# A change to a kernel

A Trainium2 kernel in raw Bass. Each change is traced through the code before it is run; then its result is given, and at the end why.

## The inputs

From the reference program:

~~~python
D_MODEL = 1024
BATCH = 1
SEQ = 256
DEPTH = 1
M_HEADS = 4
M_HEAD_DIM = 128
M_WIDTH = M_HEADS * M_HEAD_DIM
M_CONV = 4
M_CHUNK = 64
A_HEADS = 8
A_HEAD_DIM = 64
A_WIDTH = A_HEADS * A_HEAD_DIM
MOBA_BLOCK = 256
MOBA_TOPK = 3
Q_BLOCK = 64
ROPE_THETA = 10000.0
D_FF = ((8 * D_MODEL + 3 * 256 - 1) // (3 * 256)) * 256
N_MOD = 6
IN_SPLITS = (M_WIDTH, M_WIDTH, M_WIDTH, M_WIDTH, M_HEADS, M_HEADS, A_WIDTH, A_WIDTH, A_WIDTH, D_MODEL, D_MODEL)
D_IN = 4 * M_WIDTH + 2 * M_HEADS + 3 * A_WIDTH + 2 * D_MODEL
F_GATE_OFFSET = 4 * M_WIDTH + M_HEADS
RMS_EPS = 1e-6
DEPTH_2 = 2
N_MEM = 256
EPS = 1e-6
A_WIDTH_2 = 512
CONV_WIDTH = 3
POOL_WINDOWS = (2, 4, 8, 16)
POOL_GROUP = 128
B_WIDTH = 512
C_HEADS = 8
C_LATENT = 128
C_HEAD_DIM = 64
IDX_HEADS = 8
IDX_DIM = 64
DSA_TOPK_MAX = 256
Q_BLOCK_2 = 128
REL_BUCKETS = 32
REL_MAX_DIST = 128
D_HEADS = 4
D_KEY = 128
D_VAL = 128
CHUNK = 64
X_HEADS = 4
X_HEAD_DIM = 256
N_KEYS = 128
N_EXPERTS = 16384
PEER_HEADS = 8
PEER_TOPK = 16
def setup_inputs(seed=0):
    out = dict(first_inputs(seed))
    for name, value in second_inputs(seed + 1).items():
        if name != "x":
            out[name + "_2"] = value
    return out
def setup_inputs(seed=0):
    import zlib
    import numpy as np
    out = dict(_drawn_inputs(seed))
    spreads = {}
    factors = {'norm1_g': 7.333,
     'norm2_g': 4.44,
     'conv_b': 8.0,
     'm_norm_g': 7.896,
     'even_pool_scale_2': 3.864,
     'odd_kv_norm_2': 8.0,
     'odd_hg_norm_2': 8.0,
     'mem_norm_2': 8.0,
     'xattn_norm_2': 8.0,
     'peer_norm_2': 5.382,
     'final_norm_2': 2.826}
    for name, (base, spread) in spreads.items():
        noise = np.random.default_rng([zlib.crc32(name.encode()), seed]).standard_normal(out[name].shape)
        drawn = base * np.exp(spread * noise) if base else spread * noise
        out[name] = jnp.asarray(drawn.astype(out[name].dtype))
    for name, factor in factors.items():
        out[name] = (out[name] * factor).astype(out[name].dtype)
    return out
~~~

## The kernel

This version passes the check below. Parts that the changes do not touch are left out, as marked.

~~~python
from contextlib import ExitStack
import numpy as np
import concourse.bass as bass
from concourse import mybir
ALU = mybir.AluOpType
ACT = mybir.ActivationFunctionType
AXX = mybir.AxisListType.X
F32 = mybir.dt.float32
U32 = mybir.dt.uint32
I32 = mybir.dt.int32
F32R = mybir.dt.float32r
P = 128
S = 256
NT = S // P
D = 1024
# ... lines 16 to 21 left out
AH, ADH, AW = 8, 64, 512
DFF = 2816
NF = DFF // P
CH, CR, CDH = 8, 128, 64
IH, IDH = 8, 64
TOPK = 64
BUCKETS, MAXDIST = 32, 128
HH, HK = 4, 128
XH, XDH = 4, 256
PH, NK, PK = 8, 128, 16
NE = NK * NK
SEL = PH * PK
# ... lines 34 to 39 stand in the diff
PE_SLOTS = [r for r in range(RING) if r not in VE_SLOTS]
PE_ROWS = len(PE_SLOTS)
STEPS = SEL // RING
COLS = {}
for _n, _w in (("c", 8), ("mod1_b", 16), ("norm1", 8), ("b_qk", 8), ("conv_w", 32), ("conv_b", 8), ("even_conv", 12), ("pool_scale", 4)):
    COLS[_n] = (sum(w for _, w in COLS.values()), _w)
NCOL = sum(w for _, w in COLS.values())
CONST = {}
for _n, _w in (("ident", P), ("flip", P), ("ones", P), ("causal", 2 * S), ("tri", P), ("freq", 32), ("iota", 16)):
    CONST[_n] = (sum(w for _, w in CONST.values()), _w)
# ... lines 50 to 60 left out
class Plan:
    def __init__(self):
        self.first, self.fills = {}, []
        self.marks, self.taken = 0, {"vector": 0, "scalar": 0}
    def add(self, stage, n=1, taker="vector", marks=None):
        self.first[stage] = len(self.fills), self.marks
        for i in range(n):
            self.taken[taker] += 1
            self.fills.append((self.marks + (i + 1 if marks is None else marks), taker, self.taken[taker]))
        self.marks += n if marks is None else marks
    def mark(self, stage, i=0):
        return self.fills[self.first[stage][0] + i][0]
    def bank(self, stage, i=0):
        return (self.first[stage][0] + i) % 8
    def before(self, stage, i=0):
        n = self.first[stage][0] + i - 8
        return self.fills[n][1:] if n >= 0 else None
    def took(self, stage, i=0):
        return self.fills[self.first[stage][0] + i][1:]
def head_of(slot):
    return slot // 4 * 4 + slot % 2 * 2 + slot // 2 % 2
def place_of(slot, size):
    h = head_of(slot)
# ... lines 84 to 95 left out
def make_plan():
# ... lines 97 to 100 left out
    p.add("z_qk", 4)
# ... lines 102 to 114 left out
    p.add("w_out", 4)
    p.add("T1", 4)
    for i in range(NF // 2):
        p.add(f"ff_g{i}", taker="scalar")
        p.add(f"ff_u{i}")
        if i == 4:
            p.add("T2", 4)
    p.add("down", 4, marks=6)
# ... lines 123 to 125 left out
    p.add("e_z", 8)
    p.add("e_pool", 2)
    p.add("e_out", 4)
    for l in range(2):
        if l:
            p.add("T7", 4)
            p.add("o_ckv")
            p.add("o_ik")
# ... lines 134 to 154 left out
            p.add("o_out", 4)
        p.add(f"T{5 + 3 * l}", 4)
        p.add(f"x_q{l}", 4)
# ... lines 158 to 160 left out
        p.add(f"x_o{l}", 4)
        p.add(f"T{6 + 3 * l}", 4)
        for n in range(PH // 2):
            p.add(f"p_q{l}{n}", 2, taker="scalar")
# ... lines 165 to 172 left out
def tiles_in_order():
    t = [("ada", i) for i in range(4)]
    t += [("z_qk", 1), ("z_qk", 3)] + [("z_n", 2 * i + 1) for i in range(5)]
# ... lines 176 to 178 left out
    t += [("w_out", 1), ("w_out", 3)] + [(f"ff_u{i}", 0) for i in range(NF // 2)]
    t += [("down", i) for i in range(6)] + [("x_k0", 1), ("x_k0", 3), ("x_v0", 1), ("x_v0", 3)]
    t += [("e_z", 2 * i + 1) for i in range(4)] + [("e_out", 1), ("e_out", 3)]
    for l in range(2):
        if l:
            t += [("o_ik", 0), ("o_hf", 1), ("o_hi", 1), ("o_hg", 1), ("o_hq", 1), ("o_iq", 1), ("o_ql", 1), ("o_ql", 3)]
            t += [("o_out", 1), ("o_out", 3)]
        t += [(f"x_q{l}", 1), (f"x_q{l}", 3)]
        t += [(f"x_o{l}", 1), (f"x_o{l}", 3)]
        t += [(f"p_q{l}{n}", 1) for n in range(PH // 2)]
# ... lines 189 to 191 left out
def is_split(stage, i):
    return not (stage.startswith(("ada", "down", "x_k", "x_v", "e_out")) or stage == "merge" and i % 8 == 7)
def build(nc, io):
    plan = make_plan()
    tiles = tiles_in_order()
    tile_no = {}
    for n, (stage, _) in enumerate(tiles):
        tile_no.setdefault(stage, n)
    with ExitStack() as ctx:
        def sb(name, shape, dt=F32):
            return ctx.enter_context(nc.sbuf_tensor(name, shape, dt))
        def sem(name):
            return ctx.enter_context(nc.semaphore(name))
        X = sb("X", [P, NT, D])
# ... lines 206 to 214 stand in the diff
        small = sb("small", [P, NSMALL])
        pos_i = sb("pos_i", [P, NT], I32)
        rel_sb = sb("rel_sb", [BUCKETS, 8])
        st = sb("st", [P, 640])
        arena = sb("arena", [P, 24576])
        banks = ctx.enter_context(nc.psum_tensor("banks", [P, 8, 512], F32))
        bias_scratch = nc.dram_tensor("bias_scratch", [8, 2 * S], F32).ap()
        def area(at, *shape):
            n = int(np.prod(shape))
            v = arena[:, at:at + n]
# ... lines 225 to 260 left out
        fT = area(8712, NF, S)
        silu_g = area(14344, 2, 512)
        memT = area(0, KD, S)
        e_z = area(2048, 16, S)
# ... lines 265 to 281 left out
        p_top = area(22784, PH, PK)
        p_eid = sb("p_eid", [P, NT, SEL], U32)
        p_idx = sb("p_idx", [P, 16, PK], U32)
        p_pos = sb("p_pos", [P, PH, PK], U32)
        p_bits = sb("p_bits", [P, 2, SEL], U32)
# ... lines 287 to 292 left out
        stage_idx = sb("stage_idx", [P, 2, HALF], U32)
# ... lines 294 to 319 left out
        o_mask = area(19216, NT, S)
        o_score = area(19728, NT, S)
        o_work = area(20240, NT, S)
        o_rel = area(20752, 2, 512)
        onehot = arena[0:BUCKETS, 22048:22560]
        rb_sb = arena[0:8, 22560:23072]
        c_rep = gain[:, 0, :].rearrange("p (k n) -> p k n", k=KD)
        x_kT1 = sb("x_kT1", [P, 8, S])
        x_kTs, x_vs = [area(12928, 8, S), x_kT1], [area(14976, NT, D), area(0, NT, D)]
        mem_in = area(15368, NT, D)
# ... lines 330 to 336 stand in the diff
        named = {}
        def S_(name):
            if name not in named:
                named[name] = sem(name)
            return named[name]
        class Steps:
            def __init__(self, eng, own, name):
                self.eng, self.own, self.name, self.count = eng, S_(own), name, {}
            def __call__(self, ins, signal=None):
                s = self.own if signal is None else S_(signal)
                self.count[id(s)] = self.count.get(id(s), 0) + 1
                ins.then_inc(s, 1)
                self.eng.wait_ge(s, self.count[id(s)])
            def overlap(self, ins):
                n = self.count[id(self.own)] = self.count.get(id(self.own), 0) + 1
                ins.then_inc(self.own, 1)
                if n > 1:
                    self.eng.wait_ge(self.own, n - 1)
            def all(self):
                self.eng.wait_ge(self.own, self.count[id(self.own)])
            def free(self, ins, stage, i=0, wait=True):
# ... lines 358 to 360 left out
                if wait:
                    self.eng.wait_ge(took[who], n)
        def filled(eng, stage, i=0):
            eng.wait_ge(pe_filled, plan.mark(stage, i))
            return banks[:, plan.bank(stage, i), :]
        def after(eng, stage, i=0):
            who, n = plan.took(stage, i)
            eng.wait_ge(took[who], n)
        used, n_signals = [], 0
        for n, (stage, i) in enumerate(tiles):
            if stage == "ada":
                used.append([("ada_summed", PARTS * n + part + 1) for part in range(PARTS)])
                continue
            last = plan.first["down"][1] + i + 1 if stage == "down" else plan.mark(stage, i)
            if stage == "merge" and i % 8 == 7:
                used.append([(None, last - 1)] * 2 + [(None, last)] * 2)
                continue
            with_signal = 1 if (stage, i) == ("down", 5) else PARTS - 1
            used.append([("part_used", n_signals + part + 1) if part < with_signal else (None, last) for part in range(PARTS)])
            n_signals += with_signal
        split = [n for n, (stage, i) in enumerate(tiles) if is_split(stage, i)]
        def wait_used(eng, n, part):
# ... lines 383 to 390 stand in the diff
            v_phases, u_phases = 2 * layer + phase // 2, 2 * layer + (phase + 1) // 2
            return (u_phases * SEL + v_phases * STEPS * len(VE_SLOTS), v_phases * STEPS * PE_ROWS)
        block = ctx.enter_context(nc.Block())
        @block.sync
# ... lines 395 to 409 stand in the diff
        @block.gpsimd
        def _(po):
            def row(dst, name, at=0, n=None):
                a, w = ROWS[name]
                n = n or w
                return po.dma_start(dst, io["rows"][0:1, a + at:a + at + n].to_broadcast([P, n]))
            po.dma_start(rel_sb[:], io["rel_bias"]).then_inc(S_("rel_in"), 16)
            po.dma_start(onehot, io["onehot"]).then_inc(S_("onehot_in"), 16)
            po.dma_start(pos_i[:], io["pos"]).then_inc(S_("pos_in"), 16)
            po.wait_ge(S_("ada_summed"), 3 * PARTS)
            po.dma_start(small[:], io["small"]).then_inc(S_("small_in"), 16)
            row(b_rows, "gate_b", 0, 8 + 5 * BLK).then_inc(S_("b_rows_in"), 16)
            after(po, "bias_rows")
            po.dma_start(bias_scratch, rb_sb).then_inc(S_("scratch_written"), 16)
            row(mod[:, 2:, :].rearrange("p a b -> p (a b)"), "ada_b", 2 * D, 4 * D).then_inc(S_("ada_b_rest_in"), 16)
            row(gain[:, 1, :], "norm", D, D).then_inc(S_("gain_in1"), 16)
            row(area(0, 2 * D), "b_g").then_inc(S_("b_g_in"), 16)
            lows = [0]
            def low(stage, i=None):
                first = tile_no[stage]
                count = sum(st == stage for st, _ in tiles) if i is None else 1
# ... lines 431 to 440 stand in the diff
            row(m_row, "m_norm").then_inc(S_("m_row_in"), 16)
            def load_gain(n):
                po.wait_ge(S_("h_ready"), NT * (n - 1))
                row(gain[:, n % 2, :], "norm", n * D, D).then_inc(S_(f"gain_in{n % 2}"), 16)
            po.wait_ge(pe_filled, plan.mark("ada11"))
            load_gain(2)
            for i in (0, 1, 3, 4):
                low("merge", i)
            low("w_out", 0)
            po.wait_ge(pe_filled, plan.mark("merge", 15))
            po.dma_start(mem_in, io["mem"].rearrange("b (t p) d -> p (b t) d", p=P)).then_inc(S_("mem_in"), 16)
            low("w_out", 1)
            low("ff_u0")
            load_gain(3)
            for i in range(1, NF // 2):
                low(f"ff_u{i}")
                if i == 5:
                    load_gain(4)
            po.wait_ge(pe_filled, plan.mark("down", 3))
            po.dma_start(e_inv.rearrange("p a b -> p (a b)"), io["pool_inv"]).then_inc(S_("inv_in"), 16)
            load_gain(5)
            load_gain(6)
            low("e_z")
            def load_keys(layer):
                po.wait_ge(pe_filled, plan.mark(f"x{layer}_s3"))
                po.dma_start(p_keys.rearrange("p a b -> p (a b)"), io["keys"][layer]).then_inc(S_("keys_in"), 16)
            def gathers(layer):
                for phase in range(2 * NT):
                    table = io[("u", "v")[phase % 2] + str(layer)]
# ... lines 470 to 472 left out
                    pairs = (NT * layer + t) * (PH // 2)
                    if phase % 2 == 0:
                        po.wait_ge(S_("eid_ready"), pairs + 1)
                    def half_step(i, half, first):
                        po.tensor_copy(stage_idx[:, half, :], p_eid[:, t, bass.ds(i * RING + HALF * half, HALF)])\
                            .then_inc(idx_staged, 1)
                        po.wait_ge(idx_staged, i * 2 + (2 * n + half + 1))
                        if not first:
                            po.sem_inc(S_("gather_turns"), 1)
                        for r in range(HALF):
                            po.indirect_dma_start(rows_u[:, half * HALF + r, :], None, table,
                                                  bass.IndirectOffsetOnAxis(ap=stage_idx[:, half, r:r + 1], axis=0))\
                                .then_inc(row_landed[half * HALF + r], 16)
                    for half in range(2):
                        if phase % 2:
                            po.wait_ge(rows_used["vector"], by_v - RING + HALF * (half + 1))
                        elif n:
                            po.wait_ge(rows_used["vector"], by_v - 2 + half + 1)
                            po.wait_ge(rows_used["tensor"], by_pe - PE_ROWS + PE_ROWS // 2 * (half + 1))
                        half_step(0, half, True)
                    if phase % 2 == 0:
                        po.wait_ge(S_("eid_ready"), pairs + PH // 2)
                    with po.Fori(1, STEPS) as i:
                        for half in range(2):
                            if phase % 2:
                                po.wait_ge(rows_used["tensor"], i * PE_ROWS + (by_pe - PE_ROWS + PE_ROWS // 2 * (half + 1)))
                                po.wait_ge(rows_used["vector"], i * 2 + (by_v - 2 + half + 1))
                            else:
                                po.wait_ge(rows_used["vector"], i * RING + (by_v - RING + HALF * (half + 1)))
                            half_step(i, half, False)
            def low_cross(layer):
                low(f"x_q{layer}")
                load_keys(layer)
                low(f"x_o{layer}")
                for n in range(PH // 2):
                    low(f"p_q{layer}{n}")
            low_cross(0)
            gathers(0)
            low("o_ik")
            load_gain(7)
            load_gain(8)
            after(po, "p_v01", 1)
            row(lb_row.rearrange("p a b -> p (a b)"), "gamma").then_inc(S_("odd_in"), 16)
            row(h_row, "hg_norm").then_inc(S_("odd_in"), 16)
            row(kv_row, "kv_norm").then_inc(S_("odd_in"), 16)
            po.dma_start(h_mask.rearrange("p a b -> p (a b)"), io["masks"]).then_inc(S_("odd_in"), 16)
            for name in ("hf", "hi", "hg", "hq", "iq", "ql"):
                low(f"o_{name}")
            po.wait_ge(S_("hgrn_done"), 1)
            po.wait_ge(S_("scratch_written"), 16)
            for t in range(NT):
                src = bass.AP(tensor=bias_scratch.tensor, offset=P * (1 - t), ap=[[1, P], [2 * S, 8], [1, S]])
                po.dma_start(hankel[:, t, :].rearrange("p (h s) -> p h s", h=8), src).then_inc(S_("hankel_in"), 16)
            load_gain(9)
            low("o_out")
# ... lines 528 to 530 left out
        @block.tensor
        def _(pe):
            def claim(stage, i=0):
                b = plan.before(stage, i)
                if b:
                    pe.wait_ge(took[b[0]], b[1])
                return banks[:, plan.bank(stage, i), :]
            def raw(n, part):
                return wait_landed(pe, n, part).rearrange("p (k n) -> p k n", k=2)
            def product(n, fills, act):
# ... lines 541 to 548 stand in the diff
                    for (stage, i, blocks), bank in zip(fills, banks_):
                        start = part == 0
                        for out, columns, tokens, stationary in blocks:
                            for j in range(2):
                                for m, (w, a) in enumerate(pairs):
                                    x, y = w[:, j, columns], a[:, 2 * part + j, tokens]
                                    last = part == PARTS - 1 and (out, j, m) == (blocks[-1][0], 1, len(pairs) - 1)
                                    mm = pe.matmul(bank[:, out], x if stationary else y, y if stationary else x, start=start,
                                                   stop=last)
                                    start = False
                        if part == PARTS - 1:
                            mm.then_inc(pe_filled, 1)
                    if part < PARTS - 1:
# ... lines 562 to 582 left out
            def natural(stage, n_tiles, act=None, first=None, at=0):
                first = tile_no[stage] if first is None else first
                for n in range(n_tiles):
                    product(first + n, [(stage, at + 2 * n + t, [(slice(0, BLK), slice(0, BLK), cols_at(t * P, P), False)])
                                        for t in range(NT)], act)
            def attend(name, units, scores, n_keys, base, between={}):
# ... lines 589 to 593 left out
                for u, (p, t) in enumerate(units):
# ... lines 595 to 599 left out
                    if base is None:
# ... lines 601 to 610 left out
            def weighted(stage, i, t, heads, PT, values, width, n_keys, last, slot=lambda h: h):
                after(pe, last)
                bank = claim(stage, i)
                for j, h in enumerate(heads):
                    for s in range(n_keys(t)):
                        mm = pe.matmul(bank[:, j * width:(j + 1) * width], PT[:, slot(h), s, t * P:(t + 1) * P],
# ... lines 617 to 638 left out
            def ada(i):
                bank = claim(f"ada{i}")
                for part in range(PARTS):
                    w = raw(tile_no[f"ada{i}"], part)
                    for j in range(2):
                        k = 2 * part + j
                        mm = pe.matmul(bank, c_rep[:, k, :], w[:, j, :], start=(k == 0), stop=(k == KD - 1))
                    mm.then_inc(pe_filled if part == PARTS - 1 else S_("part_used"), 1)
# ... lines 647 to 652 left out
            for i in range(4):
                pe.wait_ge(S_("ada_summed"), PARTS * (i + 1))
# ... lines 655 to 659 left out
            transposed("z_qk", 2)
# ... lines 661 to 707 left out
            for t in range(NT):
                weighted("a_pv", t, t, range(AH), PT1, lambda h, s: Z[:, s, AV + h * ADH:AV + (h + 1) * ADH], ADH,
                         causal_keys, "a_t7", slot=head_of)
# ... lines 711 to 713 left out
            for c in range(2):
                n = tile_no["merge"] + 3 * c
                natural("merge", 2, first=n, at=8 * c)
# ... lines 717 to 726 left out
            natural("w_out", 2)
            norm_T(1)
            after(pe, "T1", 3)
            for i in range(NF // 2):
                product(tile_no[f"ff_u{i}"], [two_blocks(f"ff_g{i}", 0, 0), two_blocks(f"ff_u{i}", 0, 2 * P)], None)
                if i == 4:
                    norm_T(2)
            for i in range(4):
                claim("down", i)
            after(pe, f"ff_u{NF // 2 - 1}")
            for i in range(6):
                n_parts = min(PARTS, NF - PARTS * i)
                for part in range(n_parts):
                    k = PARTS * i + part
                    w = wait_landed(pe, tile_no["down"] + i, part)
                    for t in range(NT):
                        for c in range(2):
                            mm = pe.matmul(banks[:, plan.bank("down", 2 * c + t), :], fT[:, k, t * P:(t + 1) * P],
                                           w[:, c * BLK:(c + 1) * BLK], start=(k == 0), stop=(k == NF - 1))
                    mm.then_inc(pe_filled if part == n_parts - 1 else S_("part_used"), 1)
# ... lines 747 to 750 left out
            transposed("e_z", 4)
# ... lines 752 to 761 left out
            def odd():
                norm_T(7)
                after(pe, "T7", 3)
                product(tile_no["o_ik"], [
                    ("o_ckv", 0, [(cols_at(t * (P + 8), P + 8), slice(0, P + 8), cols_at(t * P, P), False) for t in range(NT)]),
                    ("o_ik", 0, [(slice(0, S), cols_at(P + 8, P), slice(0, S), True)])], None)
# ... lines 768 to 859 left out
                natural("o_out", 2)
            for l in range(2):
# ... lines 862 to 865 left out
                transposed(f"x_q{l}", 2)
                after(pe, f"x_q{l}", 3)
# ... lines 868 to 884 left out
                natural(f"x_o{l}", 2)
                norm_T(6 + 3 * l)
                after(pe, f"T{6 + 3 * l}", 3)
                for n in range(PH // 2):
                    transposed(f"p_q{l}{n}", 1)
                    if n == 0:
                        pe.wait_ge(S_("keys_in"), 16 * (l + 1))
                    after(pe, f"p_q{l}{n}", 1)
# ... lines 893 to 899 left out
                    transposed("x_k1", 2, memT)
                    natural("x_v1", 2, memT)
                for t in range(NT):
                    weighted_rows(l, t)
        @block.scalar
        def _(act):
            step = Steps(act, "scalar_step", "scalar")
            def rstd(n_heads, sums, out, width, signal=None):
                step(act.activation(out, sums, ACT.Ln, scale=1.0 / width, bias=eps_col))
                step(act.activation(out, out, ACT.Exp, scale=-0.5), signal)
            eps_col = stat(600, 1)
            highs = [0]
            def high(stage, half=None, i=0):
                n = tile_no[stage] + i
                for part in range(PARTS) if half is None else range(2 * half, 2 * half + 2):
# ... lines 915 to 923 stand in the diff
                    bank = filled(act, stage, i).rearrange("p (b t) -> p b t", b=4)
                    act.activation(HT_hi[:, 4 * g:4 * g + 4, t * P:(t + 1) * P], bank, ACT.Copy).then_inc(S_("hT_hi"), 1)
            def norm(n, src, ready):
                for t in range(NT):
                    ready(t)
                    at = n % 2 * NT + t
                    step(act.activation(H[:, t, :], src[:, t, :], ACT.Square, accum_out=stat(604 + at, 1)))
                    rstd(1, stat(604 + at, 1), stat(608 + at, 1), D, "rstd_ready")
            def attend(name, units, scale, PT, n_keys, base, sums):
                def probabilities(u):
# ... lines 934 to 945 left out
            def leave(name, u, p, t, PT, n_keys):
                bank = filled(act, f"{name}_t{u}")
                kt = n_keys(t)
                src = bank.rearrange("p (h s t) -> p h s t", h=2, s=NT)[:, :, 0:kt, :]
                step.free(act.activation(PT[:, 2 * p:2 * p + 2, 0:kt, t * P:(t + 1) * P], src, ACT.Copy),
                          f"{name}_t{u}")
            act.dma_start(cols[:], io["cols"]).then_inc(S_("cols_in"), 16)
            act.wait_ge(S_("cols_in"), 16)
            step(act.activation(stat(620, 8), named_cols(cols, COLS, "c"), ACT.Silu), "silu_c")
# ... lines 955 to 967 stand in the diff
            step(act.activation(qkT, qkT, ACT.Silu), "qk_ready")
            high("z_n", i=1)
            high("z_n", i=2)
            act.wait_ge(S_("angle_ready"), 1)
            step(act.activation(stat(128, 128), stat(128, 128), ACT.Sin), "sincos_ready")
            high("z_n", i=3)
            high("z_n", i=4)
            for t in range(NT):
                after(act, "z_n", 2 + t)
# ... lines 977 to 991 left out
            act.wait_ge(S_("hm_squares"), 1)
            rstd(MH, stat(96, 8), stat(104, 8), MDH, "hm_rstd")
            a_units = [(p, t) for p in range(4) for t in range(NT)]
            attend("a", a_units, ADH ** -0.5, PT1, lambda t: t + 1, 0, stat(272, NT, 8))
            high("merge")
            high("merge", i=1)
            for c in range(2):
                after(act, "merge", 8 * c + 3)
                step(act.activation(sg, sg, ACT.Sigmoid), "gate_ready")
                if c == 0:
                    high("merge", i=3)
                    high("merge", i=4)
            high("w_out")
            high_T("mg_T")
            high("w_out", i=1)
            high("ff_u0", 0)
            norm(1, X, lambda t: after(act, "w_out", 2 + t))
            high("ff_u0", 1)
            high_T("T1")
            for i in range(NF // 2):
                if i + 1 < NF // 2:
                    high(f"ff_u{i + 1}")
                bank = filled(act, f"ff_g{i}")
                if i >= 2:
                    after(act, f"ff_u{i - 2}")
                step.free(act.activation(silu_g[:, i % 2, :], bank, ACT.Silu), f"ff_g{i}")
                if i == 2:
                    act.wait_ge(S_("mem_in"), 16)
                    norm(2, mem_in, lambda t: None)
            norm(3, X, lambda t: after(act, "down", 2 + t))
            norm(4, X, lambda t: act.wait_ge(S_("h_ready"), 3 * NT + t + 1))
            high("e_z")
            high_T("T4")
            for i in range(1, 4):
                high("e_z", i=i)
            for l in range(2):
                if l:
                    high("o_ik")
                    norm(7, X, lambda t: after(act, f"p_v0{t}", 1))
                    high_T("T7")
                    high("o_hf")
                    high("o_hi")
                    for t in range(NT):
                        bank = filled(act, "o_hf", t)
                        step.free(act.activation(h_f[:, t, :], bank, ACT.Sigmoid), "o_hf", t)
                    high("o_hg")
                    act.wait_ge(S_("lb_diff"), 1)
                    step(act.activation(lb_row[:, 0, :], lb_row[:, 0, :], ACT.Exp))
                    step(act.activation(lb_row[:, 1, :], lb_row[:, 1, :], ACT.Exp), "lb_exp")
                    high("o_hq")
                    for t in range(NT):
                        after(act, "o_hg", t)
                        step(act.activation(h_g[:, t, :], h_g[:, t, :], ACT.Silu), "hg_ready")
                    act.wait_ge(S_("ckv_squares"), 1)
                    rstd(1, stat(288, 2), stat(290, 2), CR, "ckv_rstd")
                    high("o_iq")
# ... lines 1048 to 1050 left out
                    high("o_ql")
                    high("o_ql", i=1)
# ... lines 1053 to 1057 left out
                            step.free(act.activation(h_E[n % 2][:, 2 * i:2 * i + 2, :].rearrange("p a b -> p (a b)"), bank,
                                                     ACT.Exp), f"h_d{n}", i)
                    act.wait_ge(S_("yd_squares"), 1)
                    rstd(HH, stat(296, 8), stat(304, 8), P, "yd_rstd")
                    for u in range(8):
                        bank = filled(act, "idx", u)
                        if u >= 2:
                            act.wait_ge(S_("rel_used"), u - 1)
                        if u == 0:
                            act.wait_ge(S_("hgrn_done"), 1)
                        step.free(act.activation(o_rel[:, u % 2, :], bank, ACT.Relu, scale=IDH ** -0.5), "idx", u)
                    attend("o", [(p, t) for t in range(NT) for p in range(4)], 1.0, o_PT, lambda t: t + 1, 12,
                           stat(272, NT, 8))
                    high("o_out")
                    high_T("o_yT")
                    high("o_out", i=1)
                high(f"x_q{l}")
                norm(5 + 3 * l, X, lambda t: after(act, "o_out" if l else "e_out", 2 + t))
                high_T(f"T{5 + 3 * l}")
                high(f"x_q{l}", i=1)
                attend(f"x{l}", [(p, t) for p in range(2) for t in range(NT)], XDH ** -0.5, x_PT, lambda t: NT,
                       8 + 12 * l, stat(272, NT, 8))
                high(f"x_o{l}")
                high_T(f"x_oT{l}")
                high(f"x_o{l}", i=1)
                high(f"p_q{l}0", 0)
                norm(6 + 3 * l, X, lambda t: after(act, f"x_o{l}", 2 + t))
                high(f"p_q{l}0", 1)
                high_T(f"T{6 + 3 * l}")
                for n in range(PH // 2):
                    if n + 1 < PH // 2:
                        high(f"p_q{l}{n + 1}", 0)
                    for j in range(2):
                        bank = filled(act, f"p_q{l}{n}", j).rearrange("p (b t) -> p b t", b=2)
                        step.free(act.activation(p_qT[:, n % 2, 2 * j:2 * j + 2, :], bank, ACT.Copy), f"p_q{l}{n}", j)
                    if n + 1 < PH // 2:
                        high(f"p_q{l}{n + 1}", 1)
                    bank = filled(act, f"p_r{l}{n}").rearrange("p (b n) -> p b n", b=4)
                    step.free(act.activation(p_s1[:, 4 * n:4 * n + 4, :], bank, ACT.Copy), f"p_r{l}{n}")
                act.wait_ge(S_("top_ready"), NT * l + 1)
                step(act.activation(p_g[:, 0, :], p_g[:, 0, :], ACT.Exp), "top_exp")
                for t in range(NT):
                    act.wait_ge(S_("dots_ready"), NT * l + t + 1)
                    step(act.activation(p_act[:, t, :], p_act[:, t, :], ACT.Gelu_apprx_tanh), "gelu_ready")
                    act.wait_ge(S_("row_weights_ready"), NT * l + t + 1)
                    before = used_before(l, 2 * t + 1)[1]
                    def diagonals(i, first):
                        for j, r in enumerate(PE_SLOTS):
                            if not first:
                                act.wait_ge(rows_used["tensor"], i * PE_ROWS + (before - PE_ROWS + j + 1))
                            act.activation(diag[:, j, :], ident, ACT.Copy, scale=p_w[:, t, bass.ds(i * RING + r, 1)])\
                                .then_inc(S_("diag_ready"), 1)
# ... lines 1110 to 1117 left out
        def _(v):
# ... lines 1119 to 1125 left out
            def norm(n, src, g, shift=None, signal="h_ready", dst=H):
                for t in range(NT):
                    v.wait_ge(S_("rstd_ready"), NT * n + t + 1)
                    stt(dst[:, t, :], src[:, t, :], stat(608 + n % 2 * NT + t, 1), g, ALU.mult, ALU.mult,
                        signal if shift is None else None)
                    if shift is not None:
# ... lines 1132 to 1145 left out
            def split_T(stage):
                for i in range(4):
# ... lines 1148 to 1152 left out
                    step.free(v.tensor_tensor(HT_lo[p], bank, HT_hi[p].bitcast(F32), ALU.subtract), stage, i, wait=(i == 3))
            def take_blocks(stage, n, dst, scale=None, first=0):
                for i in range(first, first + n):
                    bank = filled(v, stage, i).rearrange("p (b t) -> p b t", b=2)
                    out = dst[:, 2 * i:2 * i + 2, :]
                    ins = v.tensor_copy(out, bank) if scale is None else v.tensor_scalar(out, bank, scale, None, ALU.mult)
                    step.free(ins, stage, i, wait=(i == first + n - 1))
            def softmax_max(name, units, mask, scale, between={}):
                for u, (p, t) in enumerate(units):
# ... lines 1162 to 1165 left out
                    if mask is None:
# ... lines 1167 to 1191 left out
            def add_to_x(stage, scale=None):
                for i in range(4):
# ... lines 1194 to 1196 left out
                    if scale is None:
# ... lines 1198 to 1237 left out
            for i in range(4):
# ... lines 1239 to 1242 left out
                step(v.tensor_tensor(HT_lo[p], h0T[p], HT_hi[p].bitcast(F32), ALU.subtract), "h0T_split")
# ... lines 1244 to 1251 left out
            for i in range(4):
                bank = filled(v, "z_qk", i)
                step(v.tensor_scalar(qk_raw[:, 2 * i, 3:], bank[:, 0:S], bq[:, 2 * i:2 * i + 1], None, ALU.add))
                step.free(v.tensor_scalar(qk_raw[:, 2 * i + 1, 3:], bank[:, S:2 * S], bq[:, 2 * i + 1:2 * i + 2], None,
                                          ALU.add), "z_qk", i)
# ... lines 1257 to 1284 left out
            ts(turns, turns, 12582912.0, ALU.subtract)
# ... lines 1286 to 1290 left out
            def rotate():
                v.wait_ge(S_("sincos_ready"), 1)
                for t in range(NT):
# ... lines 1294 to 1299 left out
                    tt(x1, tmp[0], tmp[1], ALU.subtract)
# ... lines 1301 to 1311 left out
            stt(lf, gates[:, :, 4:8], 0.0, absf, ALU.min, ALU.subtract, "logf_ready")
            bank = filled(v, "m_cum")
            step.free(v.tensor_copy(cum, bank[:, 0:8].rearrange("p (t g) -> p t g", t=NT)), "m_cum")
            tt(gcol, gates[:, :, 0:4], cum, ALU.subtract, "g_ready")
# ... lines 1316 to 1356 left out
            tt(floor, cum, negM, ALU.subtract, "m_stab_ready")
# ... lines 1358 to 1403 left out
            add_to_x("w_out", mod[:, 2, :])
            norm(1, X, mod[:, 4, :], mod[:, 3, :])
            split_T("T1")
            for i in range(NF // 2):
                after(v, f"ff_g{i}")
                bank = filled(v, f"ff_u{i}")
                f = fT[:, 2 * i:2 * i + 2, :].rearrange("p a b -> p (a b)")
                step.free(v.tensor_tensor(f, bank, silu_g[:, i % 2, :], ALU.mult), f"ff_u{i}")
# ... lines 1412 to 1415 left out
            add_to_x("down", mod[:, 5, :])
# ... lines 1417 to 1432 left out
            take_blocks("e_z", 2, e_z)
            step(v.tensor_copy(e_pv[:, :, 16:], e_z[:, 0:4, :]))
            v.wait_ge(S_("inv_in"), 16)
            for g in range(4):
# ... lines 1437 to 1444 left out
                tt(e_pool[:, g, :], e_pool[:, g, :], e_pv[:, g, 16:], ALU.subtract, "pooled_ready" if g == 3 else None)
            take_blocks("e_z", 4, e_z, first=2)
            ec = named_cols(cols, COLS, "even_conv")
            tt(e_cu[:, :, 2:], e_z[:, 8:12, :], e_z[:, 4:8, :], ALU.mult)
# ... lines 1449 to 1453 left out
            take_blocks("e_z", 2, e_z, first=6)
            tt(e_yT[:, 0:4, :], e_yT[:, 0:4, :], e_z[:, 12:16, :], ALU.mult)
# ... lines 1456 to 1466 left out
            def odd():
# ... lines 1468 to 1471 left out
                bank = filled(v, "o_ik")
                step.free(v.tensor_copy(o_ikT, bank[:, 0:S]), "o_ik")
# ... lines 1474 to 1476 left out
                tt(lb_row[:, 0, :], lb_row[:, 0, :], tmp, ALU.subtract)
                tt(lb_row[:, 1, :], lb_row[:, 1, :], tmp, ALU.subtract, "lb_diff")
# ... lines 1479 to 1574 left out
                add_to_x("o_out")
# ... lines 1576 to 1622 left out
            def top_exponents(t):
                g = p_g[:, t, :].rearrange("p (h k) -> p h k", h=PH)
                tt(g, p_top, p_top[:, :, 0:1].to_broadcast([P, PH, PK]), ALU.subtract, "top_ready")
            def row_softmax(l, t):
                g = p_g[:, t, :].rearrange("p (h k) -> p h k", h=PH)
# ... lines 1628 to 1630 left out
                tt(g, g, stat(616, 8).unsqueeze(2).to_broadcast([P, PH, PK]), ALU.mult)
# ... lines 1632 to 1661 left out
            def peer(l):
                norm(6 + 3 * l, X, gain_of(6 + 3 * l))
                split_T(f"T{6 + 3 * l}")
                for n in range(PH // 2):
# ... lines 1666 to 1676 left out
                after(v, f"p_r{l}{PH // 2 - 1}")
                for i in range(STEPS):
# ... lines 1679 to 1682 left out
                    elif i < 12 and i % 3 == 1:
                        candidates(h0, h1)
                        top_heads(h0, h1)
                    elif i < 12:
                        keys_of(1, h0, h1)
                    elif i == 12:
                        top_exponents(1)
                    elif i == 13 and l == 0:
# ... lines 1691 to 1697 left out
            for l in range(2):
# ... lines 1699 to 1702 left out
                take_blocks(f"x_q{l}", 4, x_qT)
# ... lines 1704 to 1708 left out
                add_to_x(f"x_o{l}")
                peer(l)
            norm(10, X, gain_of(10), signal="final_ready")
def constants():
# ... lines 1713 to 1724 left out
    half = ADH // 2
    put("freq", (f(10000.0) ** (-np.arange(half, dtype=f) / f(half)))[None])
# ... lines 1727 to 1744 left out
def lay_out(a):
# ... lines 1746 to 1761 left out
    t += cut(a["w_out"][0])
    for i in range(NF // 2):
        c = slice(2 * P * i, 2 * P * (i + 1))
        t.append(std(np.concatenate([a["w_gate"][0][:, c], a["w_up"][0][:, c]], 1)))
    down = np.concatenate([a["w_down"][0], np.zeros((2 * P, D), np.float32)], 0)
    t += [std(down[4 * P * i:4 * P * (i + 1)]) for i in range(6)]
# ... lines 1768 to 1770 left out
    for l in range(2):
        if l:
# ... lines 1773 to 1777 left out
            hq, hf, hi, hg = cut(wi[:, h0:h0 + 2048])
            t += [hf, hi, hg, hq] + cut(wi[:, iq0:iq0 + 512]) + cut(wi[:, 0:1024])
# ... lines 1780 to 1783 left out
    weights = np.stack(t)
# ... lines 1785 to 1799 left out
    return {"weights": weights, "cols": cols, "small": small, "rows": rows, "pos": pos, "rel_bias": a["rel_bias_2"],
            "x": a["x"], "mem": a["mem_2"], "keys": keys, "u0": a["peer_u_2"][0], "u1": a["peer_u_2"][1],
            "v0": a["peer_v_2"][0], "v1": a["peer_v_2"][1], **constants()}
def kernel(**inputs):
# ... lines 1804 to 1807 left out
    io = {n[3:]: nc.dram_tensor(n, x.shape, mybir.dt.from_np(x.dtype), kind="ExternalInput").ap() for n, x in arrays.items()}
    io["out"] = nc.dram_tensor("out_dram", (1, S, D), F32, kind="ExternalOutput").ap()
    build(nc, io)
    return run_bass_kernel_spmd(nc, [arrays], core_ids=[0]).results[0]["out_dram"]
~~~

## The check

Each version is built for the chip and then run in the instruction-level simulator with its race detector on. The run must end, and the outputs must be finite and agree with the reference within bounds. A version can fail by a data race, a semaphore race, a deadlock, NaN or inf, wrong values, a read of memory that it has not written, or a refusal by the build. The simulator fills memory that was never written with NaN and refuses most reads of bytes that still belong to an earlier tile. The race detector takes semaphore waits and drains, with what follows from them, as order. Queue order serves between TensorE's matmuls and transposes, except in the row-tile case below; on another engine it does not order a compute instruction's write after an earlier compute instruction's read, whatever the distance. It also counts as data races, when nothing orders them, two engines on one PSUM bank and 32-partition quadrant, reads included; two matmuls from different row tiles of one tiling mode into one bank and quadrant; and two Pool instructions in which different Q7 cores both read or both write the same 16 partitions, the cores being counted from each operand's start partition. A wait on an engine's compute instruction covers its earlier compute instructions. Most reads of SBUF or PSUM bytes last written under another tensor's name are refused, padding included.

## Change 1, to the kernel above

~~~diff
--- before.py
+++ after.py
@@ -34,6 +34,7 @@
 LEVELS = [128, 64, 32, 16, 8, 4, 2, 1]
 PARTS = 4
 PW = 4096 // PARTS
+RAW_RING, SPLIT_RING = 6, 3
 RING = 8
 HALF = RING // 2
 VE_SLOTS = [0, HALF]
@@ -206,9 +207,9 @@
         H = sb("H", [P, NT, D])
         HT_hi = sb("HT_hi", [P, KD, S], F32R)
         HT_lo = sb("HT_lo", [P, KD, S], F32R)
-        W = sb("W", [P, PARTS, PW])
-        W_hi = sb("W_hi", [P, PARTS, PW], F32R)
-        W_lo = sb("W_lo", [P, PARTS, PW], F32R)
+        W = sb("W", [P, RAW_RING, PW])
+        W_hi = sb("W_hi", [P, SPLIT_RING, PW], F32R)
+        W_lo = sb("W_lo", [P, SPLIT_RING, PW], F32R)
         gain = sb("gain", [P, 2, D])
         cols = sb("cols", [P, NCOL])
         const = sb("const", [P, NCONST])
@@ -330,7 +331,7 @@
         diag = area(2048, PE_ROWS, P)
         pe_filled = sem("pe_filled")
         took = {"vector": sem("vector_took"), "scalar": sem("scalar_took")}
-        part_landed = [sem(f"part_landed{i}") for i in range(PARTS)]
+        part_landed = [sem(f"part_landed{i}") for i in range(RAW_RING)]
         row_landed = [sem(f"row_landed{i}") for i in range(RING)]
         rows_used = {"vector": sem("rows_used_vector"), "tensor": sem("rows_used_tensor")}
         idx_staged = sem("idx_staged")
@@ -383,8 +384,9 @@
             name, count = used[n][part]
             eng.wait_ge(S_(name) if name else pe_filled, count)
         def wait_landed(eng, n, part):
-            eng.wait_ge(part_landed[part], 16 * (n + 1))
-            return W[:, part, :]
+            slot, turn = (PARTS * n + part) % RAW_RING, (PARTS * n + part) // RAW_RING
+            eng.wait_ge(part_landed[slot], 16 * (turn + 1))
+            return W[:, slot, :]
         def parts_before(n):
             return PARTS * split.index(n)
         def used_before(layer, phase):
@@ -395,15 +397,18 @@
         def _(sp):
             sp.dma_start(X[:], io["x"].rearrange("b (t p) d -> p (b t) d", p=P)).then_inc(S_("x_in"), 16)
             sp.dma_start(const[:], io["const"]).then_inc(S_("const_in"), 16)
-            for n in range(len(tiles)):
-                for part in range(PARTS):
-                    if n and n - 1 in split:
-                        sp.wait_ge(S_("lo_made"), parts_before(n - 1) + part + 1)
-                    elif n:
-                        wait_used(sp, n - 1, part)
-                    if n and tiles[n - 1] == ("down", 5):
-                        wait_landed(sp, n - 1, part)
-                    sp.dma_start(W[:, part, :], io["weights"][n][:, part * PW:(part + 1) * PW]).then_inc(part_landed[part], 16)
+            for m in range(PARTS * len(tiles)):
+                if m >= RAW_RING:
+                    n, part = divmod(m - RAW_RING, PARTS)
+                    if n in split:
+                        sp.wait_ge(S_("lo_made"), parts_before(n) + part + 1)
+                    else:
+                        wait_used(sp, n, part)
+                    if tiles[n] == ("down", 5):
+                        wait_landed(sp, n, part)
+                n, part = divmod(m, PARTS)
+                sp.dma_start(W[:, m % RAW_RING, :], io["weights"][n][:, part * PW:(part + 1) * PW])\
+                    .then_inc(part_landed[m % RAW_RING], 16)
             sp.wait_ge(S_("final_ready"), NT)
             sp.dma_start(io["out"].rearrange("b (t p) d -> p (b t) d", p=P), H[:]).then_inc(S_("out_written"), 16)
             sp.wait_ge(S_("out_written"), 16)
@@ -431,10 +436,11 @@
                 for n in range(first + (i or 0), first + (i or 0) + count):
                     assert parts_before(n) == lows[0]
                     for part in range(PARTS):
+                        slot = lows[0] % SPLIT_RING
                         lows[0] += 1
                         po.wait_ge(S_("hi_made"), lows[0])
-                        po.tensor_tensor(W_lo[:, part, :], W[:, part, :], W_hi[:, part, :].bitcast(F32), ALU.subtract)\
-                            .then_inc(S_("lo_made"), 1)
+                        po.tensor_tensor(W_lo[:, slot, :], W[:, (PARTS * n + part) % RAW_RING, :],
+                                         W_hi[:, slot, :].bitcast(F32), ALU.subtract).then_inc(S_("lo_made"), 1)
             low("z_qk")
             low("z_n")
             po.wait_ge(S_("m_row_free"), 1)
@@ -541,8 +547,9 @@
                 banks_ = [claim(stage, i) for stage, i, _ in fills]
                 for part in range(PARTS):
                     if act is None:
-                        pe.wait_ge(S_("lo_made"), parts_before(n) + part + 1)
-                        hi, lo = (w[:, part, :].rearrange("p (k n) -> p k n", k=2) for w in (W_hi, W_lo))
+                        q = parts_before(n) + part
+                        pe.wait_ge(S_("lo_made"), q + 1)
+                        hi, lo = (w[:, q % SPLIT_RING, :].rearrange("p (k n) -> p k n", k=2) for w in (W_hi, W_lo))
                         pairs = [(hi, HT_hi), (lo, HT_hi), (hi, HT_lo)]
                     else:
                         pairs = [(raw(n, part), act)]
@@ -915,9 +922,9 @@
                     q = highs[0]
                     assert q == parts_before(n) + part, (stage, i, part)
                     highs[0] += 1
-                    if q >= PARTS:
-                        wait_used(act, split[q // PARTS - 1], part)
-                    act.activation(W_hi[:, part, :], wait_landed(act, n, part), ACT.Copy).then_inc(S_("hi_made"), 1)
+                    if q >= SPLIT_RING:
+                        wait_used(act, split[(q - SPLIT_RING) // PARTS], (q - SPLIT_RING) % PARTS)
+                    act.activation(W_hi[:, q % SPLIT_RING, :], wait_landed(act, n, part), ACT.Copy).then_inc(S_("hi_made"), 1)
             def high_T(stage):
                 for i in range(4):
                     t, g = i // 2, i % 2
@@ -955,13 +962,15 @@
             act.wait_ge(S_("eps_set"), 1)
             act.wait_ge(S_("x_in"), 16)
             norm(0, X, lambda t: None)
-            high("z_qk")
             step.free(act.activation(stat(448, 2 * KD), filled(act, "ada")[:, 0:2 * KD], ACT.Copy), "ada")
             for i in range(4):
                 after(act, "T0", i)
                 t, g = i // 2, i % 2
                 p = (slice(None), slice(4 * g, 4 * g + 4), slice(t * P, (t + 1) * P))
                 act.activation(HT_hi[p], h0T[p], ACT.Copy).then_inc(S_("hT_hi"), 1)
+                if i == 0:
+                    high("z_qk", 0)
+            high("z_qk", 1)
             high("z_qk", i=1)
             high("z_n")
             act.wait_ge(S_("conv_ready"), 1)
~~~

### Trace

1. Hunks in order.
 - Constants: `RAW_RING, SPLIT_RING = 6, 3`.
 - Buffers: `W` goes from 4 to 6 slots of 1024 fp32 per partition; `W_hi` and `W_lo` go from 4 to 3.
 - `part_landed` goes from 4 to 6 semaphores.
 - `wait_landed`: the slot becomes (4n+part)%6 and the turn (4n+part)//6.
 - `sync`: one loop over pieces m; piece m waits for the release of piece m-6.
 - Pool `low`: `W_lo`/`W_hi` slot is `lows[0] % 3`, `W` slot is (4n+part)%6.
 - Tensor `product`: q = parts_before(n)+part, slot q%3.
 - Scalar `high`: `W_hi` slot q%3; from q=3 on it waits for piece q-3 to be used.
 - Scalar start: `high("z_qk")` is split into half 0 inside the T0 loop after i=0 and half 1 after the loop.

2. Space. Before: 3 x 4 x 4096 B = 49152 B per partition. After: 6 x 4096 + 2 x 3 x 4096 = 49152 B. Nothing grows. There are two more semaphores; the Trainium skill's overview gives 256 per NeuronCore, and the total is not printed, so this is only a small increase.

3. Raw ring: can two DMAs share a `part_landed` count? Pieces 0..5 go out with no wait, one per slot. Piece 6 goes to slot 0, turn 1, after divmod(0,4)=(0,0): `wait_used(sp, 0, 0)`, that is `ada_summed` >= 1. Piece 22 (slot 4, turn 3) waits for piece 16, tile 4 part 0, which is z_qk: `lo_made` >= 1. That increment follows the Pool read of `W`, and the Pool instruction waited `hi_made`, which follows the ScalarE read after its landing wait. So piece 16 has landed and both readers are finished before the slot is rewritten. The DMA page's rule of one semaphore per in-flight slot is kept.

4. Exception: tile ("down", 5) has n_parts = min(4, 22-20) = 2, so parts 2 and 3 are loaded but never read. `if tiles[n] == ("down", 5): wait_landed(sp, n, part)` makes SP wait for those landings, with the slot computed for the same piece. This closes for the DMA side.

5. Split ring hazards. `high` writes `W_hi` slot q%3 after piece q-3 is used: `wait_used(act, split[(q - SPLIT_RING) // PARTS], (q - SPLIT_RING) % PARTS)`. For q=3 that is split[0], part 0; for q=4 it is split[0], part 1; for q=7 it is split[1], part 0. The PE's use of q-3 came after `lo_made` >= q-2, so the Pool read of `W_hi` is also over. Pool writes `W_lo` slot q%3 after `hi_made` >= q+1, whose increment comes behind that same use. All three engines take slot q%3, because `low` and `high` assert q against `parts_before`. There is no overwrite race here.

6. Has the ring of 3 changed what a whole-tile `high` depends on? Before, the last piece of a tile, q=4k+3, waited for part 3 of tile k-1. Now it waits for q-3 = 4k, part 0 of the same tile k. So every call `high(stage)` with `half=None` holds ScalarE until the PE has consumed part 0 of that very tile. This is harmless only if the PE's part 0 needs nothing that ScalarE does later.

7. z_qk, the place the diff rearranges. T0 i=0 is copied, then parts 0 and 1 (q=0,1) need no split-ring wait. T0 copies 1..3 follow. Half 1 runs q=2 without a wait, and q=3 waits for z_qk part 0. By then all four `HT_hi` copies have been issued; VectorE makes `HT_lo` ("h0T_split") from them and Pool makes `W_lo` piece 0. The PE can proceed, so this closes.

8. z_qk i=1, z_n and merge. For these the activations were prepared earlier (h0T in `HT_hi`), so part 0 can be consumed while ScalarE waits, as far as printed. Several PE lines between z_qk and merge (661-707) are left out; nothing is claimed for them.

9. w_out. ScalarE order:
 `high("w_out")`
 `high_T("mg_T")`
 `high("w_out", i=1)`.
The first call does four parts; part 3 waits for use of w_out tile 0 part 0. On the PE, `natural("w_out", 2)` has `act=None`, so `pairs = [(hi, HT_hi), (lo, HT_hi), (hi, HT_lo)]`: its part 0 reads `HT_hi`, whose mg_T content is written by `high_T("mg_T")`, queued behind the blocked call. The PE's wait for mg_T is in left-out lines 717-726. If it is there, the cycle closes; if it were absent, the w_out matmuls would read old data, which the version before could not have tolerated.

10. ff_u0, where more lines are printed. ScalarE:
 `high("ff_u0", 0)`
 `norm(1, ...)`
 `high("ff_u0", 1)`
 `high_T("T1")`.
Half 1 is range(2,4): parts 2 and 3. Part 2, q=4k+2, waits for q-3 = 4k-1, the last part of w_out tile 1. Part 3 waits for split index k, part 0: ff_u0 itself. `used` gives it ("part_used", count), which only the PE's ff_u0 part 0 can bring about.

11. What does that PE part wait for? `norm_T(1)`, then `after(pe, "T1", 3)`, then `product(tile_no["ff_u0"], ...)`. T1 bank 3 is taken by VectorE `split_T("T1")`, whose last instruction subtracts `HT_hi[p].bitcast(F32)`. That operand is written by `high_T("T1")`, with `hT_hi` as its signal. The wait in `split_T` is in left-out lines 1148-1152, but the read itself forces such an order. ScalarE waits for PE, PE for VectorE, VectorE for ScalarE's next queue entry. The skill's PSUM page states that the ScalarE queue is strict FIFO, so `high_T` cannot pass the wait.

12. Could the `part_used` count be met early by another tile? Counts are assigned in tile order and raised by the PE in the same order; reaching this one takes ff_u0 part 0 itself. No escape.

13. The same shape recurs: `high("e_z")` before `high_T("T4")`, `high("o_ik")` before `norm(7)` and `high_T("T7")`, `high("o_out")` before `high_T("o_yT")`, `high(f"x_q{l}")` before `norm(5 + 3 * l)`, `high(f"x_o{l}")` before `high_T(f"x_oT{l}")`, and `high(f"p_q{l}0", 1)` before `high_T(f"T{6 + 3 * l}")`. In each, part 3 stands before the transposed activations that part 0 needs. Only z_qk was reordered.

14. Weighing. The raw ring, slots and space close. The reduced split ring makes ScalarE wait on itself through PE and VectorE, on every schedule, first at w_out (by the unseen mg_T wait) and otherwise at ff_u0. Nothing earlier in the printed code produces a race or wrong data. The forecast is a hang.

Verdict before the run: it deadlocks (chance of passing: 3 in 100).

### Result

The version deadlocked.

~~~text
DeadlockException: Deadlock detected!
simulate(): machine quiescent with 7 timeline(s) still parked — deadlock:
  Core 0: ACT waits for PE, PE waits for DVE, DVE waits for ACT.
  The program has branches, so an instruction said to be still to come may never run.
  Core 0: ACT is stuck at I-8978 (EventSemaphore, just before kernel.py:927): part_used (Sem124) is 57 and must be >= 58. PE I-3169 (Matmult, kernel.py:563) would add 1, but comes 13 instructions after I-3156, where PE is stuck; 174 more instructions would add to it.
  Core 0: PE is stuck at I-3156 (EventSemaphore, just before kernel.py:563): vector_took (Sem101) is 71 and must be >= 75. DVE I-11012 (TensorTensor, kernel.py:1162) would add 1, but DVE is stuck at it; 202 more instructions would add to it.
  Core 0: DVE is stuck at I-11012 (TensorTensor, kernel.py:1162): hT_hi (Sem169) is 4 and must be >= 5. ACT I-8981 (Activation, kernel.py:932) would add 1, but comes 2 instructions after I-8978, where ACT is stuck; 43 more instructions would add to it.
  Core 0: SP is stuck at I-267 (DMACopy, kernel.py:410): lo_made (Sem123) is 47 and must be >= 48. PL I-840 (TensorTensor, kernel.py:442) would add 1, but PL is stuck at it; 168 more instructions would add to it.
  Core 0: PL is stuck at I-840 (TensorTensor, kernel.py:442): hi_made (Sem136) is 47 and must be >= 48. ACT I-8979 (Activation, kernel.py:927) would add 1, but comes 1 instruction after I-8978, where ACT is stuck; 168 more instructions would add to it.
~~~

## Trying a fix

Step 9 found it: ACT waits at `part_used` 57 of 58, PE at `vector_took` 71 of 75, DVE at `hT_hi` 4 of 5. `hi_made` 47 puts ACT before piece 47, `w_out` tile 0 part 3. `SPLIT_RING` 3 needs half 1 behind each `high_T`.

~~~diff
--- before.py
+++ after.py
@@ -515,5 +515,4 @@
             low_cross(0)
             gathers(0)
-            low("o_ik")
             load_gain(7)
             load_gain(8)
@@ -523,5 +522,5 @@
             row(kv_row, "kv_norm").then_inc(S_("odd_in"), 16)
             po.dma_start(h_mask.rearrange("p a b -> p (a b)"), io["masks"]).then_inc(S_("odd_in"), 16)
-            for name in ("hf", "hi", "hg", "hq", "iq", "ql"):
+            for name in ("ik", "hf", "hi", "hg", "hq", "iq", "ql"):
                 low(f"o_{name}")
             po.wait_ge(S_("hgrn_done"), 1)
@@ -1011,18 +1010,21 @@
                     high("merge", i=3)
                     high("merge", i=4)
-            high("w_out")
+            high("w_out", 0)
             high_T("mg_T")
+            high("w_out", 1)
             high("w_out", i=1)
             high("ff_u0", 0)
             norm(1, X, lambda t: after(act, "w_out", 2 + t))
+            high_T("T1")
             high("ff_u0", 1)
-            high_T("T1")
             for i in range(NF // 2):
                 if i + 1 < NF // 2:
-                    high(f"ff_u{i + 1}")
+                    high(f"ff_u{i + 1}", 0)
                 bank = filled(act, f"ff_g{i}")
                 if i >= 2:
                     after(act, f"ff_u{i - 2}")
                 step.free(act.activation(silu_g[:, i % 2, :], bank, ACT.Silu), f"ff_g{i}")
+                if i + 1 < NF // 2:
+                    high(f"ff_u{i + 1}", 1)
                 if i == 2:
                     act.wait_ge(S_("mem_in"), 16)
@@ -1030,13 +1032,15 @@
             norm(3, X, lambda t: after(act, "down", 2 + t))
             norm(4, X, lambda t: act.wait_ge(S_("h_ready"), 3 * NT + t + 1))
-            high("e_z")
+            high("e_z", 0)
             high_T("T4")
+            high("e_z", 1)
             for i in range(1, 4):
                 high("e_z", i=i)
             for l in range(2):
                 if l:
-                    high("o_ik")
+                    high("o_ik", 0)
                     norm(7, X, lambda t: after(act, f"p_v0{t}", 1))
                     high_T("T7")
+                    high("o_ik", 1)
                     high("o_hf")
                     high("o_hi")
@@ -1078,20 +1082,23 @@
                     attend("o", [(p, t) for t in range(NT) for p in range(4)], 1.0, o_PT, lambda t: t + 1, 12,
                            stat(272, NT, 8))
-                    high("o_out")
+                    high("o_out", 0)
                     high_T("o_yT")
+                    high("o_out", 1)
                     high("o_out", i=1)
-                high(f"x_q{l}")
+                high(f"x_q{l}", 0)
                 norm(5 + 3 * l, X, lambda t: after(act, "o_out" if l else "e_out", 2 + t))
                 high_T(f"T{5 + 3 * l}")
+                high(f"x_q{l}", 1)
                 high(f"x_q{l}", i=1)
                 attend(f"x{l}", [(p, t) for p in range(2) for t in range(NT)], XDH ** -0.5, x_PT, lambda t: NT,
                        8 + 12 * l, stat(272, NT, 8))
-                high(f"x_o{l}")
+                high(f"x_o{l}", 0)
                 high_T(f"x_oT{l}")
+                high(f"x_o{l}", 1)
                 high(f"x_o{l}", i=1)
                 high(f"p_q{l}0", 0)
                 norm(6 + 3 * l, X, lambda t: after(act, f"x_o{l}", 2 + t))
+                high_T(f"T{6 + 3 * l}")
                 high(f"p_q{l}0", 1)
-                high_T(f"T{6 + 3 * l}")
                 for n in range(PH // 2):
                     if n + 1 < PH // 2:
~~~

Parts 0 and 1 wait only for the previous tile; half 1 now follows the ScalarE work its own part 0 needs, also around `norm_T(2)`. Pool's `low("o_ik")` would have blocked `load_gain(7)`, likely needed by `norm(7)`, so it moves behind that load. Piece order, slots and space stay. The remaining risk is the left-out PE order between `o_hf` and `o_ql`, where a similar cycle could hide. A pass is likely. Chance of passing: 82 in 100.

The patched version passed the check.

The run confirms that no deadlock remains with rings of six and three; the patched version was not run on a chip. The patch cures the fault. It gives up some overlap: part 2 could stay ahead of each `high_T`, and `low("o_ik")` now also follows the `odd_in` loads. The hunks at the `ff_u` loop and at `low("o_ik")` rest partly on left-out lines, and no run tested any hunk alone.

## Why change 1 failed

The code decides it: `if q >= SPLIT_RING:` makes piece q wait until the PE has used piece q-3. With PARTS = 4, part 3 of a tile (q = 4k+3) waits for part 0 (4k) of the same tile. At `w_out` the PE starts that part 0 only after VectorE's `split_T`, which waits for `high_T("mg_T")`, and ScalarE has that call queued behind the wait.

Before the change the split ring held four, so part 3 waited for part 3 of the previous split tile, and nothing closed the cycle.

Pool has a rule of its own: a whole-tile `low` now ends only after the PE has begun that tile, so a load that the tile's activations need has to be issued before it. No run showed that cycle.

A chip would hang too: these are plain semaphore waits, and the Trainium skill's PSUM page calls the ScalarE queue strict FIFO.

The trace in hindsight. Steps 6 and 9 decided it, and they hold. Step 9 placed the first hang at `w_out` but rested on the left-out PE wait for mg_T; the message shows that wait and settles it. Step 11 leaned on left-out lines of `split_T`; the `hT_hi` wait is now shown there for mg_T. The repeats from ff_u0 on in steps 10 and 13 were not run unrepaired; the patched version splits or reorders each of those calls. The trace did not notice the calls `high(f"ff_u{i + 1}")` inside the loop, nor the Pool order of `low("o_ik")` before `load_gain(7)`; the patched version changes both, and no run shows that either had to change.

To carry over. When a ring becomes smaller than the number of pieces issued in one batch, check whether the batch's last piece now waits for use of its own first piece, and whether that use needs anything queued later on the waiting engine, or on an engine that the wait holds up.
